# Fox attention logits from split float32r query and key halves, made by ACT and Pool while attention runs

A Trainium2 kernel in raw Bass, reviewed for correctness before it was run.

## The reference

~~~python
import jax, jax.numpy as jnp
from jax import lax
import numpy as np
D_MODEL = 1024
BATCH = 1
SEQ = 512
DEPTH = 2
CHUNK = 64
Q_BLOCK = 128
MLA_HEADS = 8
MLA_NOPE = 64
MLA_ROPE = 32
MLA_V = 64
Q_LORA = 384
KV_LORA = 256
ROPE_THETA = 10000.0
FOX_HEADS = 8
FOX_HEAD_DIM = 64
CONV_CHANNELS = 512
CONV_WIDTH = 31
FFN_HIDDEN = -(-8 * D_MODEL // (3 * 256)) * 256
N_BRANCHES = 3
RMS_EPS = 1e-6
LN_EPS = 1e-5
IN_SIZES = (
    Q_LORA,
    KV_LORA,
    MLA_ROPE,
    FOX_HEADS * FOX_HEAD_DIM,
    FOX_HEADS * FOX_HEAD_DIM,
    FOX_HEADS * FOX_HEAD_DIM,
    FOX_HEADS,
    2 * CONV_CHANNELS,
    N_BRANCHES * D_MODEL,
)
IN_WIDTH = int(sum(IN_SIZES))
IN_SPLITS = [int(v) for v in np.cumsum(IN_SIZES)[:-1]]
kernel_name = "hybrid_mla_fox_conformer_gated"
def rmsnorm(x, g):
    xf = x.astype(jnp.float32)
    y = xf * lax.rsqrt(jnp.mean(xf * xf, axis=-1, keepdims=True) + RMS_EPS)
    return (y * g.astype(jnp.float32)).astype(x.dtype)
def layernorm(x, g, b):
    xf = x.astype(jnp.float32)
    mu = jnp.mean(xf, axis=-1, keepdims=True)
    var = jnp.mean(jnp.square(xf - mu), axis=-1, keepdims=True)
    y = (xf - mu) * lax.rsqrt(var + LN_EPS)
    return (y * g.astype(jnp.float32) + b.astype(jnp.float32)).astype(x.dtype)
def apply_rope(x, cos, sin):
    half = x.shape[-1] // 2
    x1 = x[..., :half].astype(jnp.float32)
    x2 = x[..., half:].astype(jnp.float32)
    return jnp.concatenate([x1 * cos - x2 * sin, x2 * cos + x1 * sin], axis=-1).astype(x.dtype)
def block_attention(q, k, v, scale, diag_mask, cum=None):
    S = q.shape[2]
    outs = []
    for q0 in range(0, S, Q_BLOCK):
        q1 = q0 + Q_BLOCK
        s = jnp.einsum('bhqd,bhkd->bhqk', q[:, :, q0:q1], k[:, :, :q1]).astype(jnp.float32) * scale
        if cum is not None:
            s = s + cum[:, :, q0:q1, None] - cum[:, :, None, :q1]
        mask = jnp.concatenate([jnp.ones((Q_BLOCK, q0), dtype=bool), diag_mask], axis=1)
        s = jnp.where(mask, s, -jnp.inf)
        p = jax.nn.softmax(s, axis=-1).astype(v.dtype)
        outs.append(jnp.einsum('bhqk,bhkd->bhqd', p, v[:, :, :q1]))
    return jnp.concatenate(outs, axis=2)
def causal_depthwise_conv(u, w, b):
    y = lax.conv_general_dilated(
        u, w[:, None, :], window_strides=(1,), padding=[(CONV_WIDTH - 1, 0)],
        dimension_numbers=('NWC', 'WIO', 'NWC'), feature_group_count=u.shape[-1])
    return y + b
def setup_inputs(seed: int = 0) -> dict:
    key = jax.random.key(seed)
    ks = jax.random.split(key, 24)
    f32 = jnp.float32
    L = DEPTH
    def nrm(k, shape, fan_in, scale=1.0):
        return jax.random.normal(k, shape, f32) * (scale * fan_in ** -0.5)
    def gain(k, shape):
        return 1.0 + 0.05 * jax.random.normal(k, shape, f32)
    out_scale = (2.0 * DEPTH) ** -0.5
    x = jax.random.normal(ks[0], (BATCH, SEQ, D_MODEL), f32)
    positions = (jax.random.randint(ks[1], (BATCH, 1), 0, 4096, dtype=jnp.int32)
                 + jnp.arange(SEQ, dtype=jnp.int32)[None, :])
    b_forget = (jnp.linspace(1.0, 6.0, FOX_HEADS, dtype=f32)[None, :]
                + 0.1 * jax.random.normal(ks[10], (L, FOX_HEADS), f32))
    return {
        "x": x,
        "positions": positions,
        "norm_mix_g": gain(ks[2], (L, D_MODEL)),
        "w_in": nrm(ks[3], (L, D_MODEL, IN_WIDTH), D_MODEL),
        "b_gate": 0.01 * jax.random.normal(ks[4], (L, N_BRANCHES * D_MODEL), f32),
        "q_norm_g": gain(ks[5], (L, Q_LORA)),
        "w_uq": nrm(ks[6], (L, Q_LORA, MLA_HEADS * (MLA_NOPE + MLA_ROPE)), Q_LORA),
        "kv_norm_g": gain(ks[7], (L, KV_LORA)),
        "w_ukv": nrm(ks[8], (L, KV_LORA, MLA_HEADS * (MLA_NOPE + MLA_V)), KV_LORA),
        "b_forget": b_forget,
        "dw_kernel": nrm(ks[11], (L, CONV_WIDTH, CONV_CHANNELS), CONV_WIDTH),
        "dw_bias": 0.01 * jax.random.normal(ks[12], (L, CONV_CHANNELS), f32),
        "conv_ln_g": gain(ks[13], (L, CONV_CHANNELS)),
        "conv_ln_b": 0.01 * jax.random.normal(ks[14], (L, CONV_CHANNELS), f32),
        "w_bo_a": nrm(ks[15], (L, MLA_HEADS * MLA_V, D_MODEL), MLA_HEADS * MLA_V),
        "w_bo_b": nrm(ks[16], (L, FOX_HEADS * FOX_HEAD_DIM, D_MODEL), FOX_HEADS * FOX_HEAD_DIM),
        "w_bo_c": nrm(ks[17], (L, CONV_CHANNELS, D_MODEL), CONV_CHANNELS),
        "w_out": nrm(ks[18], (L, D_MODEL, D_MODEL), D_MODEL, out_scale),
        "norm_ffn_g": gain(ks[19], (L, D_MODEL)),
        "w_ffn_gate": nrm(ks[20], (L, D_MODEL, FFN_HIDDEN), D_MODEL),
        "w_ffn_up": nrm(ks[21], (L, D_MODEL, FFN_HIDDEN), D_MODEL),
        "w_ffn_down": nrm(ks[22], (L, FFN_HIDDEN, D_MODEL), FFN_HIDDEN, out_scale),
        "final_norm_g": gain(ks[23], (D_MODEL,)),
    }
def reference(x, positions, norm_mix_g, w_in, b_gate, q_norm_g, w_uq, kv_norm_g, w_ukv,
              b_forget, dw_kernel, dw_bias, conv_ln_g, conv_ln_b, w_bo_a, w_bo_b, w_bo_c,
              w_out, norm_ffn_g, w_ffn_gate, w_ffn_up, w_ffn_down, final_norm_g):
    B, S, _ = x.shape
    inv_freq = 1.0 / (ROPE_THETA ** (jnp.arange(0, MLA_ROPE, 2, dtype=jnp.float32) / MLA_ROPE))
    ang = positions.astype(jnp.float32)[..., None] * inv_freq
    cos, sin = jnp.cos(ang), jnp.sin(ang)
    idx = jnp.arange(Q_BLOCK)
    chunk_mask = (idx[:, None] // CHUNK) >= (idx[None, :] // CHUNK)
    frame_mask = idx[:, None] >= idx[None, :]
    mla_scale = (MLA_NOPE + MLA_ROPE) ** -0.5
    fox_scale = FOX_HEAD_DIM ** -0.5
    for l in range(DEPTH):
        h = rmsnorm(x, norm_mix_g[l])
        proj = jnp.einsum('bsd,dn->bsn', h, w_in[l])
        (c_q, c_kv, k_r, q_b, k_b, v_b, f_logit, conv_in, gate_logit) = jnp.split(proj, IN_SPLITS, axis=-1)
        q_a = (rmsnorm(c_q, q_norm_g[l]) @ w_uq[l]).reshape(B, S, MLA_HEADS, MLA_NOPE + MLA_ROPE)
        q_rope = apply_rope(q_a[..., MLA_NOPE:], cos[:, :, None, :], sin[:, :, None, :])
        kv = (rmsnorm(c_kv, kv_norm_g[l]) @ w_ukv[l]).reshape(B, S, MLA_HEADS, MLA_NOPE + MLA_V)
        k_rope = apply_rope(k_r, cos, sin)
        k_rope = jnp.broadcast_to(k_rope[:, :, None, :], (B, S, MLA_HEADS, MLA_ROPE))
        qa = jnp.concatenate([q_a[..., :MLA_NOPE], q_rope], axis=-1).transpose(0, 2, 1, 3)
        ka = jnp.concatenate([kv[..., :MLA_NOPE], k_rope], axis=-1).transpose(0, 2, 1, 3)
        va = kv[..., MLA_NOPE:].transpose(0, 2, 1, 3)
        o_a = block_attention(qa, ka, va, mla_scale, chunk_mask)
        o_a = o_a.transpose(0, 2, 1, 3).reshape(B, S, MLA_HEADS * MLA_V) @ w_bo_a[l]
        log_f = jax.nn.log_sigmoid(f_logit.astype(jnp.float32) + b_forget[l].astype(jnp.float32))
        cum = jnp.cumsum(log_f, axis=1).transpose(0, 2, 1)
        qf = q_b.reshape(B, S, FOX_HEADS, FOX_HEAD_DIM).transpose(0, 2, 1, 3)
        kf = k_b.reshape(B, S, FOX_HEADS, FOX_HEAD_DIM).transpose(0, 2, 1, 3)
        vf = v_b.reshape(B, S, FOX_HEADS, FOX_HEAD_DIM).transpose(0, 2, 1, 3)
        o_b = block_attention(qf, kf, vf, fox_scale, frame_mask, cum)
        o_b = o_b.transpose(0, 2, 1, 3).reshape(B, S, FOX_HEADS * FOX_HEAD_DIM) @ w_bo_b[l]
        u = conv_in[..., :CONV_CHANNELS] * jax.nn.sigmoid(conv_in[..., CONV_CHANNELS:])
        u = causal_depthwise_conv(u, dw_kernel[l], dw_bias[l])
        u = jax.nn.silu(layernorm(u, conv_ln_g[l], conv_ln_b[l]))
        o_c = u @ w_bo_c[l]
        g = jax.nn.sigmoid(gate_logit + b_gate[l])
        g_a, g_b, g_c = jnp.split(g, N_BRANCHES, axis=-1)
        y = g_a * o_a + g_b * o_b + g_c * o_c
        x = x + y @ w_out[l]
        h = rmsnorm(x, norm_ffn_g[l])
        ff = jax.nn.silu(h @ w_ffn_gate[l]) * (h @ w_ffn_up[l])
        x = x + ff @ w_ffn_down[l]
    return rmsnorm(x, final_norm_g)
_drawn_inputs = setup_inputs
def setup_inputs(seed=0):
    import zlib
    import numpy as np
    out = dict(_drawn_inputs(seed))
    spreads = {}
    factors = {'norm_mix_g': 3.176,
     'b_gate': 8.0,
     'q_norm_g': 8.0,
     'kv_norm_g': 8.0,
     'dw_bias': 8.0,
     'conv_ln_g': 3.938,
     'conv_ln_b': 8.0}
    for name, (base, spread) in spreads.items():
        noise = np.random.default_rng([zlib.crc32(name.encode()), seed]).standard_normal(out[name].shape)
        drawn = base * np.exp(spread * noise) if base else spread * noise
        out[name] = __import__('jax').numpy.asarray(drawn.astype(out[name].dtype))
    for name, factor in factors.items():
        out[name] = (out[name] * factor).astype(out[name].dtype)
    return out
~~~

## The kernel before

This version passed the check below.

Parts that the change does not touch are left out, as marked.

~~~python
from contextlib import ExitStack, contextmanager
import numpy as np
import concourse.bass as bass
from concourse import mybir
F32 = mybir.dt.float32
F32R = mybir.dt.float32r
BF16 = mybir.dt.bfloat16
I32 = mybir.dt.int32
ALU = mybir.AluOpType
ACT = mybir.ActivationFunctionType
AX_X = mybir.AxisListType.X
P = 128
DEPTH, D, T = 2, 1024, 512
DT = D // P
TT = T // P
Q_LORA, KV_LORA = 384, 256
NOPE, ROPE, VDIM, HEADS = 64, 32, 64, 8
PAIRS = HEADS // 2
CONV, TAPS = 512, 31
CT = CONV // P
FFN = 2816
FT = FFN // P
THETA = 10000.0
RMS_EPS, LN_EPS = 1e-6, 1e-5
MLA_SCALE = (NOPE + ROPE) ** -0.5
FOX_SCALE = NOPE ** -0.5
CHUNK_MASK = 64
MASKED = -1e30
C_Q = 0
C_KV = C_Q + Q_LORA
C_KR = C_KV + KV_LORA
C_QB = C_KR + ROPE
C_KB = C_QB + HEADS * NOPE
C_VB = C_KB + HEADS * NOPE
C_F = C_VB + HEADS * NOPE
C_CONV = C_F + HEADS
C_GATE = C_CONV + 2 * CONV
IN_WIDTH = C_GATE + 3 * D
PARAMS = (("norm_mix_g", 8), ("norm_ffn_g", 8), ("b_gate", 24), ("q_norm_g", 3), ("kv_norm_g", 2), ("dw_bias", 4),
          ("conv_ln_g", 4), ("conv_ln_b", 4))
R_MIX, R_FFN, R_BG, R_Q, R_KV, R_DWB, R_LNG, R_LNB = (sum(n for _, n in PARAMS[:i]) for i in range(8))
ROWS = sum(n for _, n in PARAMS)
G_ROWS = [DEPTH * sum(n for _, n in PARAMS[:i]) + (DT if i else 0) for i in range(8)]
PARAM_ROWS = DEPTH * ROWS + DT
MISC = ROPE + HEADS
CONV_CH, LAT_CH, UP_CH, QKV_CH, MERGE_CH, OUT_CH, FFN_CH, DOWN_CH = 8, 8, 8, 12, 48, 8, 44, 24
CHUNKS = CONV_CH + LAT_CH + UP_CH + QKV_CH + MERGE_CH + OUT_CH + FFN_CH + DOWN_CH
FRONT = 6
FAST = (FT - FRONT) // 2
PRODUCTS = 7
FAST_LOOPS = 2
SPLITS = CHUNKS + 2 * FRONT + PRODUCTS * FAST - FFN_CH
TILES = 8 + 6 + 14 + 12 + 48 + 8 + 2 * FRONT + 8
EVENTS = 8 + 8 + 15 + 12 + 48 + 8 + 2 * FRONT + PRODUCTS * FAST + 24
EVACS = TILES - 10
UP_COPIES = 10
BANKS = 4
SCORE_BANKS = 3
STEPS = 2 * HEADS * TT
RAW, SPLIT = 4, 2
DOWN_K = (6, 8, 8)
DOWN_AT = (0, 6, 14)
RAW_CREDIT, EVAC_CREDIT, EXP_CREDIT, TURN_CREDIT, O_CREDIT, STD_CREDIT = RAW, BANKS, SCORE_BANKS, 2, 1, 1
PART_CREDIT, HALF_CREDIT = 10, 3
CONV_TAPS = (0, 0, 1, 1, 2, 2, 1, 0)
UP_TAPS = (0, 0, 1, 1, 0, 3, 1, 1)
LN_TURNS = 3
PASS2_TURNS = D // P // 2
CENTRE = ((), (0, 1), (2, 3), ())
SWISH = ((), (0, 1), (2, 3), ())
OC_LOW = ((), (0,), (1, 2), (3,))
FEED = ("v0", "q0", "k0", "v1", "q1", "k1", "v2", "q2", "k2", "v3", "q3", "k3", "g0", "g1", "g2", "g3", "g4", "g5")
FEED_STEPS = (4, 3, 3, 4, 3, 4, 3, 4, 3, 3, 4, 3, 4, 3, 4, 3, 4, 3)
FEED_END = [sum(FEED_STEPS[:n + 1]) - 1 for n in range(len(FEED))]
FEED_UNITS = [u for n in FEED_STEPS for u in {3: (3, 3, 2), 4: (2, 2, 2, 2)}[n]] + [3, 3]
GATES_AHEAD = 3
V_TURN_STEPS = {12: 0, 20: 1, 28: 2, 36: 3}
PASS1 = [(3, c) for c in range(4)] + [(j, c) for j in range(GATES_AHEAD) for c in (2, 3)] + [(j, c) for j in range(4, 8) for c in range(4)]
PASS1_TAPS = [3, 3, 2, 2] + [1] * 5 + [2, 5, 3, 1, 0]
STEP_TAPS = [1 + (g % 3 == 1) for g in range(62)] + [1, 1]
TAP_LIST = [(0, k) for k in range(sum(CONV_TAPS) + sum(UP_TAPS))]
TAP_LIST += [(c, k) for k in range(TAPS) for c in (1, 2, 3, 0) if (c, k) not in TAP_LIST]
STEP_TAPS[61] += CT * TAPS - sum(CONV_TAPS) - sum(UP_TAPS) - sum(PASS1_TAPS) - sum(STEP_TAPS)
assert min(STEP_TAPS) >= 0 and sum(FEED_UNITS) == 8 * len(FEED) + 6 and FEED_END[-1] == 61
P_AT = (0, P, 3 * P, 6 * P)
FOX_ORDER = ((0, 0, 0), (1, 0, P), (0, 3, 2 * P), (1, 3, 6 * P), (0, 1, 10 * P), (1, 1, 0), (0, 2, 2 * P), (1, 2, 5 * P))
CUM_ROWS = 32 + HEADS
CUM_HI = ROPE
P_T_STEP = 3 * P
P_T_SIZE = 3 * P_T_STEP + T
CHUNK_LIST = (
    [(1024, None, 1, 1)] * 2 + [(512, None, 1, 1)] * 2 + [(1024, None, 1, 1)] * 2 + [(4 * MISC, None, 1, 2)] * 2
    + [(1024, None, 1, 1)] * 8
    + [(384, None, 1, 3)] * 2 + [(768, None, 2, 3)] * 2 + [(512, None, 2, 2)] * 2 + [(512, None, 1, 1), (512, None, TT, 1)]
    + [(1024, None, 1, 1)] * 12
    + [(1024, None, 1, 1)] * (2 * GATES_AHEAD) + [(1024 if c < 2 else 512, None, 1, 1) for _, c in PASS1]
    + [(1024, None, 1, 1), (512, None, 1, 1)] * 8
# ... lines 98 to 102 left out
RING_COUNTS = [16 * sum(c[3] for c in CHUNK_LIST[i::RAW]) for i in range(RAW)]
SQUARES, FEEDS = 5 + CT + 2 * DT, 5 + CT + DT + DT + FT + DT
LAT_AT = {2: (0, 1), 3: (2,), 4: (3, 4)}
LAST = (len(PASS1) + 16 + 8 + 2 * FRONT + 8) % BANKS
SUMS = (LAST + 1) % BANKS
UP_TILES = (1, 1, 2, 2, 2, 2, 0, TT)
UP_EVENTS = (1, 1, 2, 2, 2, 2, 1, TT)
HALVES = [(i + ROPE // 2) % ROPE for i in range(ROPE)]
MISC_AT = [16 * sum(c[3] for c in CHUNK_LIST[i % RAW:i + 1:RAW]) for i in (6, 7)]
LAT, CONVS, UP, QKV, MERGE, MERGE2, OUT, FF, DOWN = 0, 8, 16, 24, 36, 68, 84, 92, 136
F_HOME = FT - DOWN_K[0]
W_SLOT = (0, 1, 2, 0, 1, 2, 3)
RAW_G2, RAW_G1, RAW_U1, RAW_U2 = 0, 1, 2, 3
LO_G2, LO_U2, LO_S3, LO_S4, LO_U1, LO_S1, LO_S2 = 4, 5, 6, 7, 1, 2, 3
FAST_AT = FF + 2 * FRONT
SUM_BASE = 4 * FAST
HALF_ORDER = ("t0", "t1", "t2", "t3", "b11", "b21", "b22")
LATE = ()
T_LOWS = {8: (0, 1), 9: (2, 3)}
H_NORM_AT, T_SUMS_AT = 4, 6
HALF_AT = {name: n + 1 for n, name in enumerate(HALF_ORDER)}
HALVES_MADE = len(HALF_ORDER)
RAW_FAST = [16 * sum(c[3] for c in CHUNK_LIST[s:FAST_AT + s + 1:RAW]) for s in range(RAW)]
HALF = T // 2
LAST_CH = len(DOWN_K)
X_BLOCKS = 4
WARM = (8, 4)
X_TILES = DT // X_BLOCKS
X_COPIES = (4, 5, 3, 2, 6, 7)
X_EARLY = 2
OWN = 1 + 1 + 4 + 2 + STEPS + DT + 1 + 1
TWO_PI = 2 * np.pi
ROUND = 1.5 * 2.0 ** 23
PI_PARTS = (6.28125, 4058 / 2.0 ** 21, 3.0199160e-7)
PI_DOWN = 3.1415925
def split_views(kind, size, to, of):
    return [(to[:, 0:size], of[:, 0:size])]
def step_of(g):
# ... lines 141 to 173 left out
def trunk(nc, dram, out):
    KB = 1024
# ... lines 176 to 219 left out
    neg_max = sb("neg_max", [P, 4])
    row_sum = sb("row_sum", [P, 4])
    row_inv = sb("row_inv", [P, 4])
    std_col = sb("std_col", [P, TT])
    rstd_col = sb("rstd_col", [P, TT])
    cum_x = sb("cum_x", [P, T], F32R)
    r0 = free[0]
    free[0] += 91 * KB
    assert free[0] <= nc.sbuf_usable_end, free[0] - nc.sbuf_usable_end
    head_col = sb("head_col", [P, PAIRS])
    q_t = at("q_t", r0, [P, HEADS, T])
    k_t = at("k_t", r0 + 16 * KB, [P, HEADS, T])
    v_n = at("v_n", r0 + 32 * KB, [P, TT, HEADS * VDIM])
    oa_hi = at("oa_hi", r0 + 40 * KB, [P, PAIRS, T], F32R)
    oa_lo = at("oa_lo", r0 + 48 * KB, [P, PAIRS, T], F32R)
    ob_hi = at("ob_hi", r0 + 56 * KB, [P, PAIRS, T], F32R)
    ob_lo = at("ob_lo", r0 + 64 * KB, [P, PAIRS, T], F32R)
    p_b = at("p_b", r0 + 85 * KB, [P, 12 * P])
    p_t = [at(f"p_t{e}", r0 + 72 * KB + 4 * e * P_T_SIZE, [P, TT * P_T_STEP + 3 * P]) for e in range(2)]
    o_raw = at("o_raw", tmp_off + 4 * KB, [P, T])
    c_hi = at("c_hi", r0 + 40 * KB, [P, 5, T], F32R)
    c_lo = at("c_lo", r0 + 50 * KB, [P, 5, T], F32R)
    rstd_q = at("rstd_q", r0 + 60 * KB, [P, T])
    rstd_kv = at("rstd_kv", r0 + 62 * KB, [P, T])
    lat_sq = [at(f"lat_sq{i}", r0 + (64 + 2 * i) * KB, [P, T]) for i in range(2)]
# ... lines 245 to 300 left out
    with ExitStack() as ctx:
        bank = [ctx.enter_context(nc.psum_tensor(f"bank{i}", [P, 512], F32)) for i in range(8)]
# ... lines 303 to 305 left out
        def sem(name):
            return ctx.enter_context(nc.semaphore(name))
# ... lines 308 to 325 left out
        std_ready = sem("std_ready")
        rstd_ready = sem("rstd_ready")
        sig_done = sem("sig_done")
        act_own = sem("act_own")
        dve_own = sem("dve_own")
        forget_z = sem("forget_z")
        forget_l = sem("forget_l")
        cum_ready = sem("cum_ready")
        cum_zero = sem("cum_zero")
        cum_hi = sem("cum_hi")
        cum_low = sem("cum_low")
        cum_put = sem("cum_put")
        kr_ready = sem("kr_ready")
        misc_half = sem("misc_half")
        misc_ready = sem("misc_ready")
        kr_put = sem("kr_put")
        vt_done = sem("vt_done")
        v_ready = sem("v_ready")
        mask_zero = sem("mask_zero")
        mask_put = sem("mask_put")
        score_done = sem("score_done")
        max_ready = sem("max_ready")
        exp_done = sem("exp_done")
        norm_done = sem("norm_done")
        turn_done = sem("turn_done")
# ... lines 351 to 400 left out
        f_home = lambda n: f_hi[:, (n + F_HOME) % FT, :]
        def passed(eng):
            eng.sem_inc(wait_held, 1)
        block = ctx.enter_context(nc.Block())
        @block.sync
        def _(sp):
            n = [0]
            freed, summed = Count(), Count()
            def load(*parts, free=None):
                slot = n[0] % RAW
                if free is None:
# ... lines 412 to 520 left out
        def _(pool):
# ... lines 522 to 524 left out
            def clear(acc):
                nc.gpsimd.memset(acc[:], 0.0).then_inc(acc_zero, 1)
                pool.wait_ge(acc_zero, zero.add())
            def first_square():
                pool.wait_ge(sq_ready, sq.add())
                pool.sem_inc(sq_added, 1)
                pool.wait_ge(sq_added, sq.value)
            def add_square(acc, ring, i):
                pool.wait_ge(sq_ready, sq.add())
                nc.gpsimd.tensor_tensor(acc[:], acc[:], ring[i % 2][:], ALU.add).then_inc(sq_added, 1)
                pool.wait_ge(sq_added, sq.value)
            def pair_low(pair):
                hi_out, lo_out = (oa_hi, ob_hi)[pair // PAIRS], (oa_lo, ob_lo)[pair // PAIRS]
                pool.wait_ge(o_hi_done, ohi.add())
                nc.gpsimd.tensor_tensor(lo_out[:, pair % PAIRS, :], o_raw[:], hi_out[:, pair % PAIRS, :].bitcast(F32),
                                        ALU.subtract).then_inc(o_lo_done, 1)
                pool.wait_ge(o_lo_done, ol.add())
                passed(pool)
            for s, credit in ((lo_done, RAW_CREDIT), (evac_done, EVAC_CREDIT), (exp_done, EXP_CREDIT), (part_out, PART_CREDIT), (half_out, HALF_CREDIT),
                              (turn_out, TURN_CREDIT), (o_hi_done, O_CREDIT), (o_lo_done, O_CREDIT), (std_ready, STD_CREDIT),
                              (sq_ready, DT), (sq_added, DT)):
                pool.sem_inc(s, credit)
            nc.gpsimd.memset(ones[:], 1.0).then_inc(zero_ok, 1)
            nc.gpsimd.memset(eps_t[:, 0:1], RMS_EPS).then_inc(zero_ok, 1)
            nc.gpsimd.memset(eps_t[:, 1:2], LN_EPS).then_inc(zero_ok, 1)
            nc.gpsimd.memset(eps_t[:, 2:3], RMS_EPS / MLA_SCALE ** 2).then_inc(zero_ok, 1)
            nc.gpsimd.memset(u_pad[:, :, 0:TAPS - 1], 0.0).then_inc(zero_ok, 1)
            for l in layers([(sq, SQUARES), (zero, 2), (stat, 6), (pv, HEADS),
                                      (evac, EVACS), (fed, FEEDS), (ohi, HEADS), (ol, HEADS), (own, 2), (fz, 1), (rt, 2)]):
                pool.wait_ge(stat_done, stat.add())
                passed(pool)
                if l:
                    nc.gpsimd.memset(u_pad[:, :, 0:TAPS - 1], 0.0).then_inc(zero_ok, 1)
                first_square()
                for j in range(1, 3):
# ... lines 560 to 563 left out
                F = slice(ROPE, MISC)
                evac.add(6)
                pool.wait_ge(misc_ready, l + 1)
                passed(pool)
                nc.gpsimd.tensor_scalar(key_a[F, :], misc_t[F, :], b_l[F, :], 0.0, ALU.add, ALU.min).then_inc(forget_m, 1)
                nc.gpsimd.tensor_scalar(misc_t[F, :], misc_t[F, :], b_l[F, :], None, ALU.add).then_inc(pool_own, 1)
                pool.wait_ge(forget_m, fz.add())
                passed(pool)
                nc.gpsimd.tensor_scalar(f_sum[F, :], key_a[F, :], 2.0, None, ALU.mult).then_inc(pool_own, 1)
                pool.wait_ge(pool_own, own.add(2))
                nc.gpsimd.tensor_tensor(f_sum[F, :], f_sum[F, :], misc_t[F, :], ALU.subtract).then_inc(forget_z, 1)
                pool.wait_ge(forget_z, fz.value)
                M = slice(NOPE + ROPE, NOPE + ROPE + TT)
                if l == 0:
                    pool.wait_ge(trig, 2)
                    pool.wait_ge(const_ok, 3)
                nc.gpsimd.memset(q_t[M, :, :], 0.0).then_inc(mask_zero, 1)
                nc.gpsimd.memset(k_t[M, :, :], 0.0).then_inc(mask_zero, 1)
                pool.wait_ge(mask_zero, 2 * (l + 1))
                half = ones[M, 0:CHUNK_MASK].unsqueeze(1).broadcast_to([TT, HEADS, CHUNK_MASK])
                for b in range(TT):
                    mine = ident[M, NOPE + ROPE + b:NOPE + ROPE + b + 1]
                    first, second = b * P, b * P + CHUNK_MASK
                    nc.gpsimd.tensor_scalar(q_t[M, :, first:first + CHUNK_MASK], half, mine, None, ALU.mult).then_inc(mask_put, 1)
                    nc.gpsimd.tensor_scalar(k_t[M, :, second:second + CHUNK_MASK], half, mine, MASKED, ALU.mult, ALU.mult).then_inc(mask_put, 1)
                pool.wait_ge(mask_put, 2 * TT * (l + 1))
                if l == 0:
                    nc.gpsimd.tensor_scalar(cum_x[:], ident[:].unsqueeze(1).broadcast_to([P, TT, P]), 0.0, None, ALU.mult).then_inc(cum_zero, 1)
                    pool.wait_ge(cum_zero, 1)
                    nc.gpsimd.memset(head_col[:], 0.0).then_inc(cum_zero, 1)
                    pool.wait_ge(cum_zero, 2)
                    for n in range(4):
                        first = 32 * n + n // 2
                        nc.gpsimd.tensor_copy(head_col[32 * n:32 * n + HEADS, :],
                                              ident[32 * n:32 * n + HEADS, first:first + HEADS:2]).then_inc(cum_zero, 1)
                        pool.wait_ge(cum_zero, 3 + n)
                evac.add(CONV_CH + 2)
                for g in range(HEADS):
                    if g % 4 == 0:
                        pool.wait_ge(rope_turned, rt.add())
                    rows = slice(ROPE * (g % 4), ROPE * (g % 4 + 1))
                    nc.gpsimd.tensor_tensor(q_t[NOPE:NOPE + ROPE, g, :], rope_t[rows, g // 4 * 2, :],
                                            rope_t[rows, g // 4 * 2 + 1, :], ALU.add).then_inc(rope_put, 1)
                evac.add(12)
                for pair in range(2 * PAIRS):
                    if pair:
                        pair_low(pair - 1)
                    if pair == 1:
                        pool.wait_ge(cum_hi, 2 * (l + 1))
                        passed(pool)
                        nc.gpsimd.tensor_tensor(cum_x[32 - CUM_HI:32 - CUM_HI + HEADS, :], f_sum[F, :], cum_x[F, :].bitcast(F32),
                                                ALU.subtract).then_inc(cum_low, 1)
                        pool.wait_ge(cum_low, l + 1)
                pair_low(2 * PAIRS - 1)
                pv.add(HEADS)
                first_square()
                for j in range(1, CT):
                    add_square(ln_acc, ln_sq, j)
                stat.add(2)
                pool.wait_ge(feed_lo, fed.add(5 + CT))
                passed(pool)
                clear(x_acc)
# ... lines 626 to 636 left out
        def _(act):
# ... lines 638 to 651 left out
            def last_split(n):
                i = DOWN + DOWN_CH - LAST_CH + n
                size, dmas = CHUNK_LIST[i][0], CHUNK_LIST[i][3]
                act.wait_ge(raw_ready[i % RAW], rr[i % RAW].add(16 * dmas))
                nc.scalar.copy(last_hi[:, n * 1024:n * 1024 + size], raw[i % RAW][:, 0:size]).then_inc(hi_done, 1)
            def feed(src, gain, hi, sq, i, first=False):
                nc.scalar.activation(hi, src, ACT.Copy, scale=gain).then_inc(feed_hi, 1)
# ... lines 659 to 674 left out
            def first_rstd():
                act.wait_ge(stat_done, stat.add())
                nc.scalar.copy(rstd_x[:], stat_bank[:]).then_inc(std_ready, 1)
            def first_tables():
                act.wait_ge(par_turned, 2)
                nc.scalar.copy(params[:, DEPTH * DT:PARAM_ROWS], o_bank[:, DEPTH * DT:PARAM_ROWS])
                nc.scalar.copy(dwk[:], o_bank[:, P:P + CT * DEPTH * TAPS].rearrange("p (c k) -> p c k", c=CT)).then_inc(par_ok, 1)
            def angle_tables():
                act.wait_ge(angles, 2)
                nc.scalar.activation(cos_t[:], tmp[2][:], ACT.Sin).then_inc(trig, 1)
                nc.scalar.activation(sin_t[:], tmp[3][:], ACT.Sin, scale=const_sb[:, 3 * P + 1:3 * P + 2]).then_inc(trig, 1)
            def exp_table():
                nc.scalar.activation(exp_sink[:], eps_t[:, 0:1], ACT.Exp)
            def attention(l):
                F = slice(ROPE, MISC)
                def turn(g):
                    act.wait_ge(turn_done, tn.add())
                    if g % 8 == 0:
                        if g:
                            act.wait_ge(pv_done, pv.value)
                        pv.add()
                    _, e, q, _ = step_of(g)
                    to = p_t[e][:, q * P:q * P + (q + 1) * P_T_STEP].rearrange("p (k c) -> p k c", c=P_T_STEP)[:, :, 0:P]
                    nc.scalar.copy(to, t_bank[g % 2][:, 0:(q + 1) * P].rearrange("p (k q) -> p k q", q=P)).then_inc(turn_out, 1)
                def pair_out(pair):
                    hi_out = (oa_hi, ob_hi)[pair // PAIRS]
                    act.wait_ge(pv_done, ohi.add())
                    act.wait_ge(o_lo_done, olo.value)
                    olo.add()
                    nc.scalar.copy(o_raw[:], o_bank[:])
                    nc.scalar.copy(hi_out[:, pair % PAIRS, :], o_bank[:]).then_inc(o_hi_done, 1)
                def weights(ended):
                    for n in ended:
                        split(QKV + n + 2)
                        evac.add()
                for g in range(0, STEPS, 2):
# ... lines 711 to 715 left out
                        weights(ended)
                    for step in (g, g + 1):
                        act.wait_ge(max_ready, mx.add())
                        _, _, q, p_at = step_of(step)
                        w = (q + 1) * P
                        nc.scalar.activation(p_b[:, p_at:p_at + w], s_bank[score_slot(step)][:, 0:w], ACT.Exp,
                                             bias=neg_max[:, step % 4:step % 4 + 1],
                                             accum_out=row_sum[:, step % 4:step % 4 + 1]).then_inc(exp_done, 1)
                    if g < STEPS - 2:
                        weights(ended)
                    if g % 8 == 4 and g > 8:
                        pair_out(g // 8 - 1)
                    if g == 10:
                        act.wait_ge(cum_ready, l + 1)
                        for e in range(2):
                            nc.scalar.copy(cum_x[64 * e + CUM_HI:64 * e + CUM_HI + HEADS, :], f_sum[F, :]).then_inc(cum_hi, 1)
                    if g == 14:
                        nc.scalar.copy(head_of[:], head_col[:].unsqueeze(2).broadcast_to([P, PAIRS, P])).then_inc(cum_put, 1)
                    if g == 18:
                        act.wait_ge(cum_low, l + 1)
                        nc.scalar.copy(cum_x[96 - CUM_HI:96 - CUM_HI + HEADS, :], cum_x[32 - CUM_HI:32 - CUM_HI + HEADS, :].bitcast(F32)).then_inc(cum_put, 1)
                    if g - 4 in V_TURN_STEPS:
                        act.wait_ge(vt_done, vt.add())
                        v = V_TURN_STEPS[g - 4]
                        nc.scalar.copy(v_n[:, :, v * P:(v + 1) * P],
# ... lines 741 to 757 left out
            act.wait_ge(par_turned, 1)
            nc.scalar.copy(params[:, 0:DEPTH * DT], s_bank[0][:, 0:DEPTH * DT]).then_inc(par_ok, 1)
            act.wait_ge(par_ok, 1)
            def first_split(c):
                act.wait_ge(raw_ready[c], rr[c].add(16))
                nc.scalar.copy(w_hi[c][:], raw[c][:]).then_inc(hi_done, 1)
            first_split(0)
            for j in range(DT):
                act.wait_ge(x_turned, j + 1)
                nc.scalar.activation(h_hi[:, j, :], x_bank[j][:], ACT.Copy, scale=params[:, j:j + 1]).then_inc(feed_hi, 1)
                if j == 3:
                    for early in range(X_EARLY):
                        act.wait_ge(feed_lo, early + 1)
                        nc.scalar.copy(x_t[:, early, :], x_bank[early][:]).then_inc(x_early, 1)
                if j == 5:
                    first_split(1)
# ... lines 774 to 777 left out
            for l in layers([(ev, EVENTS), (evac, EVACS), (sqa, SQUARES), (stat, 6), (own, 1), (lr, 5), (mt, EVENTS), (olo, HEADS), (vt, PAIRS),
# ... lines 779 to 782 left out
                for c in range(LAT_CH):
# ... lines 784 to 797 left out
                    if c in (0, 1, 3, 4, 5):
                        act.wait_ge(evac_done, evac.add())
                        act.wait_ge(sq_added, sqa.value - 1)
                        sqa.add()
# ... lines 802 to 805 left out
                    if c == 7:
                        nc.scalar.copy(misc_b[0:MISC, :], s_bank[(LAST * l + 5) % BANKS][64:64 + MISC, :]).then_inc(misc_half, 1)
                        root(kv_std, KV_LORA, 0)
                        if l == 0:
                            angle_tables()
                evac.add()
                for c in range(CONV_CH):
                    split(CONVS + c + 2)
                    evac.add()
                    if c % 2 == 0:
                        act.wait_ge(evac_done, evac.value)
                        nc.scalar.activation(tmp[1][:], tmp[0][:], ACT.Sigmoid).then_inc(sig_done, 1)
                    if c == 1:
# ... lines 819 to 822 left out
                    for j in LAT_AT.get(c - 1, ()):
                        act.wait_ge(lat_ready, lr.add())
                        nc.scalar.copy(c_hi[:, j, :], c_raw[:, j, :]).then_inc(feed_hi, 1)
                    if 3 <= c < 7:
                        if c == 3:
# ... lines 828 to 831 left out
                for c in range(UP_CH):
                    for m in range(UP_TILES[c]):
# ... lines 834 to 851 left out
                        else:
                            act.wait_ge(mm_done, mt.add())
                            nc.scalar.copy(v_n[:, m, :], b[:]).then_inc(evac_act, 1)
                    if c == 6:
                        mt.add()
# ... lines 857 to 1007 left out
                for i in range(2):
                    for c in range(12):
# ... lines 1010 to 1020 left out
                        if c % 3 == 2:
                            act.wait_ge(evac_done, evac.add())
                            j = i * 4 + c // 3
                            if not last:
# ... lines 1025 to 1030 left out
                        if last and i == 1 and c == 2:
                            act.wait_ge(out_turned, TT)
                            for t in range(TT):
                                nc.scalar.copy(tmp[t][:], bank[TT + t][:]).then_inc(out_copied, 1)
            for half in range(2):
                cols = slice(half * HALF, (half + 1) * HALF)
                two = slice(2 * half, 2 * half + 2)
                act.wait_ge(evac_done, evac.add())
                if half == 0:
                    act.wait_ge(sq_added, sqa.value - 1)
# ... lines 1041 to 1048 left out
        def _(dve):
# ... lines 1050 to 1070 left out
            def misc_weights(l, part):
# ... lines 1072 to 1075 left out
                by = params[:, l * DT + 4 * part:l * DT + 4 * part + 4].unsqueeze(2).broadcast_to([P, 4, MISC])
                nc.vector.tensor_tensor(to, of, by, ALU.mult).then_inc(lo_done, 1)
            def last_split(n):
                i = DOWN + DOWN_CH - LAST_CH + n
                at_n = slice(n * 1024, n * 1024 + CHUNK_LIST[i][0])
                dve.wait_ge(hi_done, hi.add())
                nc.vector.tensor_tensor(last_lo[:, at_n], raw[i % RAW][:, 0:CHUNK_LIST[i][0]], last_hi[:, at_n].bitcast(F32),
                                        ALU.subtract).then_inc(lo_done, 1)
            tiles = [0]
            def tile_ready():
                dve.wait_ge(mm_done, mm.add())
                tiles[0] += 1
                return (tiles[0] - 1) % BANKS
            def evacuated(ins):
                ins.then_inc(evac_done, 1)
                out_n.add()
            def evacuated_here():
                dve.wait_ge(evac_done, out_n.value)
            def scaled(to, b, by, rows=slice(0, P), scale=None):
                if scale is None:
                    return nc.vector.tensor_tensor(to, s_bank[b][rows, :], by[rows, :], ALU.mult)
# ... lines 1097 to 1130 left out
            def attention():
# ... lines 1132 to 1137 left out
                    nc.vector.tensor_scalar(p, p, row_inv[:, n:n + 1], None, ALU.mult).then_inc(norm_done, 1)
                def put(name):
                    dve.wait_ge(mm_done, mm.add())
                    kind, pair = name[0], int(name[1])
                    from_bank = feed_bank[FEED.index(name) % 2]
                    if kind == "g":
                        evacuated(nc.vector.tensor_tensor(q_t[:, pair, :], from_bank[:], rstd_x[:], ALU.mult))
                    elif kind == "v":
                        if pair >= 2:
                            dve.wait_ge(vt_done, vt.value + (pair - 1))
                        evacuated(nc.vector.tensor_tensor(tmp[pair % 2][:], from_bank[:], rstd_x[:], ALU.mult))
                    elif kind == "q":
                        evacuated(nc.vector.scalar_tensor_tensor(q_t[:, 2 * pair, :], from_bank[:], FOX_SCALE, rstd_x[:], ALU.mult, ALU.mult))
                    else:
                        evacuated(nc.vector.tensor_tensor(k_t[:, 2 * pair, :], from_bank[:], rstd_x[:], ALU.mult))
                def fill(taps):
                    for _ in range(taps):
                        tap(*next(taps_left))
                for g in range(0, STEPS, 2):
                    ended = [n for n, end in enumerate(FEED_END) if g - 4 <= end < g - 2]
                    taps = STEP_TAPS[g] + STEP_TAPS[g + 1]
                    for step in (g, g + 1):
                        n, q = step % 4, step_of(step)[2]
                        dve.wait_ge(score_done, score.add())
                        nc.vector.tensor_reduce(neg_max[:, n:n + 1], s_bank[score_slot(step)][:, 0:(q + 1) * P], AX_X, ALU.max,
                                                negate=True).then_inc(max_ready, 1)
                    for n in ended:
                        put(FEED[n])
# ... lines 1166 to 1186 left out
            def first_split(i):
                dve.wait_ge(hi_done, hi.add())
                nc.vector.tensor_tensor(w_lo[i][:], raw[i][:], w_hi[i][:].bitcast(F32), ALU.subtract).then_inc(lo_done, 1)
            copied = iter(X_COPIES)
            def copy_x():
# ... lines 1192 to 1246 left out
            for l in layers([(hi, SPLITS - 2), (mm, EVENTS), (out_n, EVACS), (own, OWN), (taps, CT * TAPS), (sig, 4 + 24 + FRONT),
# ... lines 1248 to 1255 left out
                for c in range(LAT_CH):
# ... lines 1257 to 1266 left out
                    elif c == 7:
# ... lines 1268 to 1271 left out
                        evacuated_here()
                        nc.vector.tensor_tensor(misc_t[0:MISC, :], misc_t[0:MISC, :], rstd_x[0:MISC, :], ALU.mult).then_inc(misc_ready, 1)
                    else:
                        mm.add()
# ... lines 1276 to 1288 left out
                F = slice(ROPE, MISC)
# ... lines 1290 to 1609 left out
        def _(pe):
# ... lines 1611 to 1614 left out
            part, half = Count(PART_CREDIT), Count(HALF_CREDIT)
            def products(bank_t, rows, slot, cols, m, k_tiles, rhs, k0, first, last, fresh, first_x, half_read=False):
                for k in range(k_tiles):
                    if first_x and k in (2, 4):
# ... lines 1619 to 1628 left out
                return ins
            def chunk(i, rhs, tiles=1, k_tiles=DT, cols=P, k0=0, first=True, last=True, rows=P, fresh=False,
                      bank_free=None, first_x=False, half_read=False):
                pe.wait_ge(lo_done, lo.add())
                for m in range(tiles):
                    if first:
                        if bank_free:
                            bank_free(m)
                        else:
                            pe.wait_ge(evac_done, ev.add())
                        nt[0] += 1
                    products(s_bank[(nt[0] - 1) % BANKS], rows, i % SPLIT, cols, m, k_tiles, rhs, k0, first, last,
                             fresh and m == 0, first_x, half_read).then_inc(mm_done, 1)
            h = lambda k: (h_hi[:, k, :], h_lo[:, k, :])
            def misc_chunk(i, part):
                pe.wait_ge(lo_done, lo.add())
                if part == 0:
                    pe.wait_ge(x_ready, len(X_COPIES))
                    pe.wait_ge(x_early, X_EARLY)
                    pe.wait_ge(evac_done, ev.add())
                    nt[0] += 1
                for k in range(4):
# ... lines 1651 to 1656 left out
            def statistic(src, n_sq):
                pe.wait_ge(sq_added, sqa.add(n_sq))
                pe.wait_ge(std_ready, std.value)
                nc.tensor.matmul(stat_bank[:], ones[:], src[:], start=True, stop=True).then_inc(stat_done, 1)
                std.add()
            def value_chunk(i, k, bank_free):
# ... lines 1663 to 1676 left out
            def attention(l, rhs):
                fed = ev.value + EVAC_CREDIT
                units = [(n, k) for n in range(len(FEED) + 1) for k in range(DT)]
                def latent_logits(g):
                    _, e, q, _ = step_of(g)
                    head, rows, w = 2 * (g // 8) + e, NOPE + ROPE + TT, (q + 1) * P
                    pe.wait_ge(exp_done, ex.add())
                    nc.tensor.matmul(s_bank[score_slot(g)][:, 0:w], q_t[0:rows, head, q * P:w], k_t[0:rows, head, 0:w],
                                     start=True, stop=True).then_inc(score_done, 1)
                def fox_logits(g):
                    pair, q = g // 8 - PAIRS, step_of(g)[2]
                    if g % 8 == 0:
                        pe.wait_ge(evac_done, fed + FEED.index(f"k{pair}") + 1)
                    if g == STEPS // 2:
                        pe.wait_ge(cum_put, 2 * (l + 1))
                    ex.add()
                    pe.wait_ge(exp_done, ex.add())
                    w = (q + 1) * P
                    b = [s_bank[score_slot(g + e)] for e in range(2)]
                    for e in range(2):
                        rows = slice(NOPE * e, NOPE * (e + 1))
                        nc.tensor.matmul(b[e][:, 0:w], q_t[rows, 2 * pair, q * P:w], k_t[rows, 2 * pair, 0:w], start=True, stop=True)
                    for e in range(2):
                        rows = slice(64 * e, 64 * e + CUM_ROWS)
                        nc.tensor.matmul(b[e][:, 0:w], head_of[rows, pair, :], cum_x[rows, 0:w], start=False, stop=True, skip_group_check=True)
                    for e in range(2):
                        nc.tensor.matmul(b[e][:, q * P:w], ident_b[:], mask_b[:], start=False, stop=True,
                                         skip_group_check=True).then_inc(score_done, 1)
                def logits(g):
                    if g < STEPS // 2:
                        latent_logits(g)
                        latent_logits(g + 1)
                    else:
                        fox_logits(g)
                def unit():
                    n, k = units.pop(0)
                    bank_t = feed_bank[n % 2] if n < len(FEED) else s_bank[0]
                    if k == 0:
# ... lines 1715 to 1717 left out
                        if n == len(FEED):
                            pe.wait_ge(exp_done, ex.value + 1)
                        pe.wait_ge(evac_done, fed + max(n - 1, 0))
                        ev.add()
                    w = slice(k * P, (k + 1) * P)
# ... lines 1723 to 1737 left out
                def turn_fox_values(v):
                    pe.wait_ge(evac_done, fed + FEED.index(f"v{v}") + 1)
                    pe.wait_ge(o_hi_done, pairs_in.value)
                    vr.add()
                    for t in range(TT):
                        ins = nc.tensor.transpose(o_bank[:, t * P:(t + 1) * P], tmp[v % 2][:, t * P:(t + 1) * P], ident[:])
                    ins.then_inc(vt_done, 1)
                def values(pair, ago):
                    pe.wait_ge(o_hi_done, pairs_in.value)
                    pairs_in.add()
# ... lines 1748 to 1756 left out
                pe.wait_ge(const_ok, 3)
                pe.wait_ge(evac_done, ev.value + EVAC_CREDIT)
                pe.wait_ge(evac_act, ea.value - 1)
                pe.wait_ge(rope_put, rp.add(HEADS))
# ... lines 1761 to 1792 left out
            def turn_params():
                pe.wait_ge(in_par, 16 * len(PARAMS))
                pe.wait_ge(x_ready, 4)
                nc.tensor.transpose(o_bank[:, 0:PARAM_ROWS], par_rows[0:PARAM_ROWS, :], ident[0:PARAM_ROWS, 0:PARAM_ROWS])
                pe.wait_ge(in_dw, 16)
                R = DEPTH * TAPS
# ... lines 1799 to 1807 left out
            pe.wait_ge(in_mix, 16)
            nc.tensor.transpose(s_bank[0][:, 0:DEPTH * DT], par_rows[0:DEPTH * DT, :], ident[0:DEPTH * DT, 0:DEPTH * DT]).then_inc(par_turned, 1)
            warm(WARM[1])
            turn_x(0)
# ... lines 1812 to 2001 left out
def kernel(**inputs):
# ... lines 2003 to 2026 left out
    for name, a in arrays.items():
        dram[name[3:]] = nc.dram_tensor(name, a.shape, mybir.dt.from_np(a.dtype), kind="ExternalInput").ap()
    out = nc.dram_tensor("out_x", (T, D), F32, kind="ExternalOutput").ap()
# ... lines 2030 to 2033 left out
~~~

## The change

The Fox query–key product used plain float32 matmuls. This version splits each pair's queries and keys into a rounded float32r high half and a float32r remainder, and sums three faster products (hi·hi, lo·hi, hi·lo) in PSUM. DVE puts the raw value in the odd head slot, ACT copies the high half into the even slot, and Pool subtracts in place so that the odd slot becomes the low half. All of this reuses query and key slots that the latent heads have finished with, so no new SBUF is needed.

~~~diff
--- before.py
+++ after.py
@@ -73,16 +73,19 @@
 FEED_STEPS = (4, 3, 3, 4, 3, 4, 3, 4, 3, 3, 4, 3, 4, 3, 4, 3, 4, 3)
 FEED_END = [sum(FEED_STEPS[:n + 1]) - 1 for n in range(len(FEED))]
 FEED_UNITS = [u for n in FEED_STEPS for u in {3: (3, 3, 2), 4: (2, 2, 2, 2)}[n]] + [3, 3]
 GATES_AHEAD = 3
+HI_LATER = 2
 V_TURN_STEPS = {12: 0, 20: 1, 28: 2, 36: 3}
 PASS1 = [(3, c) for c in range(4)] + [(j, c) for j in range(GATES_AHEAD) for c in (2, 3)] + [(j, c) for j in range(4, 8) for c in range(4)]
 PASS1_TAPS = [3, 3, 2, 2] + [1] * 5 + [2, 5, 3, 1, 0]
 STEP_TAPS = [1 + (g % 3 == 1) for g in range(62)] + [1, 1]
 TAP_LIST = [(0, k) for k in range(sum(CONV_TAPS) + sum(UP_TAPS))]
 TAP_LIST += [(c, k) for k in range(TAPS) for c in (1, 2, 3, 0) if (c, k) not in TAP_LIST]
 STEP_TAPS[61] += CT * TAPS - sum(CONV_TAPS) - sum(UP_TAPS) - sum(PASS1_TAPS) - sum(STEP_TAPS)
 assert min(STEP_TAPS) >= 0 and sum(FEED_UNITS) == 8 * len(FEED) + 6 and FEED_END[-1] == 61
+FOX_PARTS = [n for n, name in enumerate(FEED) if name[0] in "qk"]
+FOX_HI_STEP = {n: FEED_END[n] // 2 * 2 + 4 + HI_LATER for n in FOX_PARTS}
 P_AT = (0, P, 3 * P, 6 * P)
 FOX_ORDER = ((0, 0, 0), (1, 0, P), (0, 3, 2 * P), (1, 3, 6 * P), (0, 1, 10 * P), (1, 1, 0), (0, 2, 2 * P), (1, 2, 5 * P))
 CUM_ROWS = 32 + HEADS
 CUM_HI = ROPE
@@ -228,8 +231,10 @@
     assert free[0] <= nc.sbuf_usable_end, free[0] - nc.sbuf_usable_end
     head_col = sb("head_col", [P, PAIRS])
     q_t = at("q_t", r0, [P, HEADS, T])
     k_t = at("k_t", r0 + 16 * KB, [P, HEADS, T])
+    q_fox = at("q_fox", r0, [P, HEADS, T], F32R)
+    k_fox = at("k_fox", r0 + 16 * KB, [P, HEADS, T], F32R)
     v_n = at("v_n", r0 + 32 * KB, [P, TT, HEADS * VDIM])
     oa_hi = at("oa_hi", r0 + 40 * KB, [P, PAIRS, T], F32R)
     oa_lo = at("oa_lo", r0 + 48 * KB, [P, PAIRS, T], F32R)
     ob_hi = at("ob_hi", r0 + 56 * KB, [P, PAIRS, T], F32R)
@@ -334,8 +339,10 @@
         cum_zero = sem("cum_zero")
         cum_hi = sem("cum_hi")
         cum_low = sem("cum_low")
         cum_put = sem("cum_put")
+        fox_hi = sem("fox_hi")
+        fox_lo = sem("fox_lo")
         kr_ready = sem("kr_ready")
         misc_half = sem("misc_half")
         misc_ready = sem("misc_ready")
         kr_put = sem("kr_put")
@@ -539,8 +546,16 @@
                 nc.gpsimd.tensor_tensor(lo_out[:, pair % PAIRS, :], o_raw[:], hi_out[:, pair % PAIRS, :].bitcast(F32),
                                         ALU.subtract).then_inc(o_lo_done, 1)
                 pool.wait_ge(o_lo_done, ol.add())
                 passed(pool)
+            def fox_low(l, part):
+                name = FEED[FOX_PARTS[part]]
+                raw_of, halves = ((q_t, q_fox), (k_t, k_fox))[name[0] == "k"]
+                pair = int(name[1])
+                pool.wait_ge(fox_hi, 2 * PAIRS * l + part + 1)
+                passed(pool)
+                nc.gpsimd.tensor_tensor(halves[:, 2 * pair + 1, :], raw_of[:, 2 * pair + 1, :], halves[:, 2 * pair, :].bitcast(F32),
+                                        ALU.subtract).then_inc(fox_lo, 1)
             for s, credit in ((lo_done, RAW_CREDIT), (evac_done, EVAC_CREDIT), (exp_done, EXP_CREDIT), (part_out, PART_CREDIT), (half_out, HALF_CREDIT),
                               (turn_out, TURN_CREDIT), (o_hi_done, O_CREDIT), (o_lo_done, O_CREDIT), (std_ready, STD_CREDIT),
                               (sq_ready, DT), (sq_added, DT)):
                 pool.sem_inc(s, credit)
@@ -604,11 +619,15 @@
                     rows = slice(ROPE * (g % 4), ROPE * (g % 4 + 1))
                     nc.gpsimd.tensor_tensor(q_t[NOPE:NOPE + ROPE, g, :], rope_t[rows, g // 4 * 2, :],
                                             rope_t[rows, g // 4 * 2 + 1, :], ALU.add).then_inc(rope_put, 1)
                 evac.add(12)
+                parts = 0
                 for pair in range(2 * PAIRS):
                     if pair:
                         pair_low(pair - 1)
+                    while parts < len(FOX_PARTS) and FOX_HI_STEP[FOX_PARTS[parts]] < 8 * pair + 12:
+                        fox_low(l, parts)
+                        parts += 1
                     if pair == 1:
                         pool.wait_ge(cum_hi, 2 * (l + 1))
                         passed(pool)
                         nc.gpsimd.tensor_tensor(cum_x[32 - CUM_HI:32 - CUM_HI + HEADS, :], f_sum[F, :], cum_x[F, :].bitcast(F32),
@@ -686,8 +705,14 @@
             def exp_table():
                 nc.scalar.activation(exp_sink[:], eps_t[:, 0:1], ACT.Exp)
             def attention(l):
                 F = slice(ROPE, MISC)
+                fed = evac.value
+                def fox_high(n):
+                    of, to = ((q_t, q_fox), (k_t, k_fox))[FEED[n][0] == "k"]
+                    pair = int(FEED[n][1])
+                    act.wait_ge(evac_done, fed + n + 1)
+                    nc.scalar.copy(to[:, 2 * pair, :], of[:, 2 * pair + 1, :]).then_inc(fox_hi, 1)
                 def turn(g):
                     act.wait_ge(turn_done, tn.add())
                     if g % 8 == 0:
                         if g:
@@ -724,8 +749,11 @@
                     if g < STEPS - 2:
                         weights(ended)
                     if g % 8 == 4 and g > 8:
                         pair_out(g // 8 - 1)
+                    for n in FOX_PARTS:
+                        if FOX_HI_STEP[n] == g:
+                            fox_high(n)
                     if g == 10:
                         act.wait_ge(cum_ready, l + 1)
                         for e in range(2):
                             nc.scalar.copy(cum_x[64 * e + CUM_HI:64 * e + CUM_HI + HEADS, :], f_sum[F, :]).then_inc(cum_hi, 1)
@@ -1146,11 +1174,11 @@
                         if pair >= 2:
                             dve.wait_ge(vt_done, vt.value + (pair - 1))
                         evacuated(nc.vector.tensor_tensor(tmp[pair % 2][:], from_bank[:], rstd_x[:], ALU.mult))
                     elif kind == "q":
-                        evacuated(nc.vector.scalar_tensor_tensor(q_t[:, 2 * pair, :], from_bank[:], FOX_SCALE, rstd_x[:], ALU.mult, ALU.mult))
+                        evacuated(nc.vector.scalar_tensor_tensor(q_t[:, 2 * pair + 1, :], from_bank[:], FOX_SCALE, rstd_x[:], ALU.mult, ALU.mult))
                     else:
-                        evacuated(nc.vector.tensor_tensor(k_t[:, 2 * pair, :], from_bank[:], rstd_x[:], ALU.mult))
+                        evacuated(nc.vector.tensor_tensor(k_t[:, 2 * pair + 1, :], from_bank[:], rstd_x[:], ALU.mult))
                 def fill(taps):
                     for _ in range(taps):
                         tap(*next(taps_left))
                 for g in range(0, STEPS, 2):
@@ -1685,18 +1713,20 @@
                                      start=True, stop=True).then_inc(score_done, 1)
                 def fox_logits(g):
                     pair, q = g // 8 - PAIRS, step_of(g)[2]
                     if g % 8 == 0:
-                        pe.wait_ge(evac_done, fed + FEED.index(f"k{pair}") + 1)
+                        pe.wait_ge(fox_lo, 2 * PAIRS * l + 2 * (pair + 1))
                     if g == STEPS // 2:
                         pe.wait_ge(cum_put, 2 * (l + 1))
                     ex.add()
                     pe.wait_ge(exp_done, ex.add())
                     w = (q + 1) * P
                     b = [s_bank[score_slot(g + e)] for e in range(2)]
-                    for e in range(2):
-                        rows = slice(NOPE * e, NOPE * (e + 1))
-                        nc.tensor.matmul(b[e][:, 0:w], q_t[rows, 2 * pair, q * P:w], k_t[rows, 2 * pair, 0:w], start=True, stop=True)
+                    for p, (a, c) in enumerate(((0, 0), (1, 0), (0, 1))):
+                        for e in range(2):
+                            rows = slice(NOPE * e, NOPE * (e + 1))
+                            nc.tensor.matmul(b[e][:, 0:w], q_fox[rows, 2 * pair + a, q * P:w], k_fox[rows, 2 * pair + c, 0:w],
+                                             start=(p == 0), stop=True, skip_group_check=True)
                     for e in range(2):
                         rows = slice(64 * e, 64 * e + CUM_ROWS)
                         nc.tensor.matmul(b[e][:, 0:w], head_of[rows, pair, :], cum_x[rows, 0:w], start=False, stop=True, skip_group_check=True)
                     for e in range(2):
~~~

## The check

The check is the build for the chip, then a run in the instruction-level simulator with its race detector on. The run must end, and the outputs must be finite and agree with the reference within bounds. The ways it can end:

A. it passes
B. a data race: two accesses to the same memory (SBUF, PSUM or DRAM) that nothing orders, a PSUM bank conflict among them
C. a semaphore race: a wait that different increments can meet, or an increment or clear that is not ordered with a wait and can change what the wait sees
D. deadlock or hang: instructions wait on each other for ever, whether the build finds the cycle, the simulator stops, or the run times out
E. NaN or inf turns up in an output or on the way
F. wrong values: finite, but they differ from the reference by more than the check allows
G. a read of memory that was never written or still holds another tile's data, or an access out of bounds
H. the build refuses the kernel: no space, an operand or instruction that the hardware rules do not allow, or a check of the builder such as low-precision accumulation
I. the chip stops the program with an error

## The review, before the run

**Schedule.** `FEED_END` is 3, 6, 9, 13, 16, 20, 23, 27, 30, 33, 37, 40, 44, 47, 51, 54, 58, 61.
- DVE puts q0, k0, q1, k1, q2, k2, q3, k3 at steps 10, 12, 20, 24, 30, 34, 40, 44.
- `FOX_HI_STEP` is 12, 14, 22, 26, 32, 36, 42, 46. All are even and below 64, so each is hit once.

**Slots reused in flight.** Latent heads 2p and 2p+1 are read at steps 8p to 8p+7.
- The raw writes to slots 1, 3, 5, 7 come at step 10, 20, 30, 40 or later. DVE has by then waited on `score_done` for that step.
- ACT's writes to the even slots come two steps after the put. They follow a `max_ready` wait that itself follows `score_done`.
- Both are ordered after PE's last latent read.

**Gates over the halves.** Gates g0 to g5 land in `q_t[:, 0..5, :]`, odd slots included, and those now hold live low halves.
- The gate puts are at steps 48, 50, 54, 58, 62 and after the loop.
- Fox pairs 0, 1, 2 read slots 0–1, 2–3, 4–5 at steps 32–39, 40–47, 48–55.
- Each put has waited for scores past those steps. This was the likeliest race, and it is closed.

**ACT's read of the raw value.** `act.wait_ge(evac_done, fed + n + 1)` uses `fed = evac.value`, taken before `weights` adds to it.
- ACT's count must include the credit and all earlier evacuations. The conv code's `act.wait_ge(evac_done, evac.value)` before reading `tmp[0]` shows that it carries the credit.
- The additions in the up-projection loop are in omitted lines, so this place deserves the least trust.
- The put is also two steps back on DVE, before the reduction whose `max_ready` ACT has already met. A correct count therefore never stalls there.

**Pool.** `fox_low` waits for `2 * PAIRS * l + part + 1`. ACT gives eight increments per layer, in the same order as `FOX_PARTS`.
- The subtraction is in place and elementwise. It reads float32 and writes float32r, like the existing `pair_low`.
- ACT has read the raw slot before `fox_hi` rises.

**Semaphore on PE.** The wait is `2 * PAIRS * l + 2 * (pair + 1)`: 2, 4, 6, 8, then 10 to 16.
- Only Pool raises `fox_lo`, in program order.
- It also carries ACT's high halves, because Pool waited on `fox_hi`.
- Pool does not wait for its own `fox_lo`, but no later Pool instruction depends on the result without passing through PE.

**Deadlock.** Pool's bound `< 8 * pair + 12` places q0, k0 in trip 1; q1, k1 in trip 2; q2 in trip 3; k2, q3 in trip 4; k3 in trip 5.
- `pair_out(pair)` runs on ACT at step 8·pair+12, so each `fox_low` needs only ACT work before that `pair_out`. The strict inequality is right, because `pair_out` precedes `fox_high` at an equal step.
- In trip 1, `cum_low` now comes after ACT step 14, and ACT waits for it only at step 18.
- PE needs the fourth pair's halves at step 56. ACT makes the last at 46, and Pool reaches it after `pair_low(4)`, which follows ACT step 44.
- No cycle was found.

**PSUM.** Only `p == 0` starts, once in each of two different banks. The later products, the cumulative term and the mask accumulate.
- Row halves 0–63 and 64–127 keep separate banks until the full-height mask matmul, as before.
- `score_done` still sits on the last matmul of each bank.

**Operands and numerics.** Both operands are float32r tensors whose every writer through those handles is float32r.
- Both halves are fully written on 128 partitions and 512 columns.
- The index pairs give hi·hi, lo·hi, hi·lo. The dropped lo·lo term is second order. `FOX_SCALE` is applied before the split.

**Next layer.** Pool's memset of the mask rows follows the last `o_hi_done`, and so follows all PE reads of the halves. Two more semaphores look affordable.

Chances: A 86%, B 4%, C 2%, D 3%, E 0.5%, F 2%, G 0.5%, H 1.5%, I 0.5%.

Forecast: A.

## The result

The version failed with a data race.

~~~text
RaceCondition: Serialization hazard (Pool instruction with Q7 core 2 reading SBUF partitions 32-47 then Pool instruction with Q7 core 0 reading SBUF partitions 32-47): the earlier instruction is Pool instruction #44 and engine Pool is only synchronized with Pool instructions through #42 when the current instruction issues; two Q7 cores both reading, or both writing, the same 16 SBUF partitions at the same time can corrupt data and hang the Pool engine (seen on trn2 hardware). Make the Pool engine wait for the earlier instruction's completion before it issues the current one.
Earlier instruction:
I-1283 :  PL TensorTensor out=[dt.float32r@k_fox_99_set+512:[[4096, 128], [1, 512]]] in=[dt.float32@k_t_97_set+512:[[4096, 128], [1, 512]], dt.float32@k_fox_99_set:[[4096, 128], [1, 512]]] op=AluOpType.subtract  update:S[fox_lo]++1
Current instruction:
I-1286 :  PL TensorTensor out=[dt.float32r@cum_x_94_set:[[512, 8], [1, 512]]] in=[dt.float32@f_sum_122_set+16384:[[512, 8], [1, 512]], dt.float32@cum_x_94_set+16384:[[512, 8], [1, 512]]] op=AluOpType.subtract  update:S[cum_low]++1
~~~

## The repair

A later version passed the same check. Against the failing version:

~~~diff
--- before.py
+++ after.py
@@ -549,18 +549,20 @@
                 passed(pool)
             def fox_low(l, part):
                 name = FEED[FOX_PARTS[part]]
                 raw_of, halves = ((q_t, q_fox), (k_t, k_fox))[name[0] == "k"]
                 pair = int(name[1])
                 pool.wait_ge(fox_hi, 2 * PAIRS * l + part + 1)
                 passed(pool)
                 nc.gpsimd.tensor_tensor(halves[:, 2 * pair + 1, :], raw_of[:, 2 * pair + 1, :], halves[:, 2 * pair, :].bitcast(F32),
                                         ALU.subtract).then_inc(fox_lo, 1)
+                pool.wait_ge(fox_lo, 2 * PAIRS * l + part + 1)
+                passed(pool)
             for s, credit in ((lo_done, RAW_CREDIT), (evac_done, EVAC_CREDIT), (exp_done, EXP_CREDIT), (part_out, PART_CREDIT), (half_out, HALF_CREDIT),
                               (turn_out, TURN_CREDIT), (o_hi_done, O_CREDIT), (o_lo_done, O_CREDIT), (std_ready, STD_CREDIT),
                               (sq_ready, DT), (sq_added, DT)):
                 pool.sem_inc(s, credit)
             nc.gpsimd.memset(ones[:], 1.0).then_inc(zero_ok, 1)
             nc.gpsimd.memset(eps_t[:, 0:1], RMS_EPS).then_inc(zero_ok, 1)
             nc.gpsimd.memset(eps_t[:, 1:2], LN_EPS).then_inc(zero_ok, 1)
             nc.gpsimd.memset(eps_t[:, 2:3], RMS_EPS / MLA_SCALE ** 2).then_inc(zero_ok, 1)
             nc.gpsimd.memset(u_pad[:, :, 0:TAPS - 1], 0.0).then_inc(zero_ok, 1)
~~~

## Why

**The fault.** The new `fox_low` issues a Pool subtraction, `.then_inc(fox_lo, 1)`, and returns without waiting for it. In trip `pair == 1` the code runs `pair_low(0)`, then `fox_low` for q0 and k0, then the old block that ends in `cum_low`.

The two instructions named in the message map onto these lines.
- The earlier one writes `k_fox` at offset 512, which is slot 1. With `2 * pair + 1` that means pair 0, so it is the k0 part. It covers all 128 partitions, so Q7 core 2 reads partitions 32–47.
- The current one is the `cum_low` subtraction. `CUM_HI = ROPE = 32`, so it writes `cum_x[0:8]`. `F = slice(ROPE, MISC)` is 32 to 40, so it reads `f_sum[32:40]` and `cum_x[32:40]`. The printed offset 16384 is 32 × 512. The message attributes its read of partitions 32–47 to core 0.

The layer is the first. The printed Pool instructions of layer 0 alone already pass 44 before layer 1 begins. They come to 29 up to and including `pair_low(0)`, then eight `fox_low`, one `cum_low` and seven more `pair_low`.

**Why nothing orders them.** The last Pool self-wait is `pool.wait_ge(o_lo_done, ol.add())` in `pair_low(0)`. That fits "synchronized with Pool instructions through #42", with q0 as #43 and k0 as #44.

Waits on two other semaphores follow before `cum_low`, and neither semaphore helps.
- `fox_hi` is raised by ACT and says nothing of Pool's own completion.
- `cum_hi` is raised by ACT at `g == 10`, before the `fox_high` copies at steps 12 and 14. It is already met when Pool arrives, and no path leads to it from `fox_lo`.

Core 0 may therefore finish its share of the k0 subtraction and start `cum_low`, reading 32–47 while core 2 still reads there.

The Trainium skill's "GPSIMD Engine Reference" states that a Q7 core goes on to the next Pool instruction once its own share is done, and that successive Pool instructions do not hold the cores together.

No bytes are contested. The earlier instruction touches key slots and the later one `f_sum` and `cum_x`. The hazard lies in two cores reading the same 16 partitions.

The version before was safe because `cum_low` directly followed `pair_low(0)` and its wait.

**The repair.** It adds `pool.wait_ge(fox_lo, 2 * PAIRS * l + part + 1)` after each subtraction. Only Pool raises `fox_lo`, once per part and eight times per layer, so for k0 in layer 0 the value is 2. It is met only when all cores have finished. This cures the fault, because Pool cannot issue `cum_low` while core 2 is still in the subtraction. It adds no wait on another engine, hence no new cycle.

For the reported pair, only the wait after k0 matters. The one after q0 is covered by it, since each core takes its work in order. The waits after the other six parts precede no partition-shifted Pool instruction before the next `pair_low` wait. A version with only the k0 wait was not run.

**Not settled.** The `passed(pool)` after the new wait follows the house pattern, but nothing shown says whether it is needed. The lines between `clear(x_acc)` and the ACT block are left out, so Pool work there cannot be judged. The repaired version passed, so the split products, PSUM flags and other semaphore counts had no part in the failure.

## On a chip

Possibly yes: the tool message says two Q7 cores reading the same 16 partitions at once can corrupt data and hang the Pool engine, "seen on trn2 hardware". The Trainium skill's "GPSIMD Engine Reference" confirms that cores run ahead of each other and describes stale reads across cores, but not this read-against-read form, so the harm itself rests on the message. No chip run of this kernel is shown.

## The review in hindsight

The review reached the right line and dismissed it: "Pool does not wait for its own `fox_lo`, but no later Pool instruction depends on the result without passing through PE." It assumed that Pool instructions need ordering only where one uses another's data. It did not ask which Q7 core reads which partitions.

It had also noted the new neighbour, "In trip 1, `cum_low` now comes after ACT step 14", but treated that only as a deadlock question.

Two things in the code pointed to the fault. First, `cum_low` shifts partitions: it writes rows 0–7 and reads `F`, rows 32–39, so core 0 reads where core 2 works. Second, the neighbouring `pair_low` waits for its own subtraction with `pool.wait_ge(o_lo_done, ol.add())`, while `fox_low`, inserted between that wait and `cum_low`, has no such wait. Tracing `cum_hi` back to ACT step 10 would have shown that it cannot stand in for the missing wait.

The review's claims on slot reuse, the gates, the PE waits, PSUM and deadlock agree with the repaired version passing with those lines unchanged.

## What to carry to other kernels

When a Pool instruction is inserted into an existing Pool sequence, look at it and at the Pool instructions around it for operands that start on different partitions, and work out which Q7 core touches which block of 16. If a different core served that block in an earlier Pool instruction that Pool has not yet waited for, both cores reading it or both writing it, Pool needs a wait that covers that instruction's completion, or an explicit drain, even when the two share no bytes and the clash is between two reads. A wait on another engine's semaphore counts only if that increment is itself ordered after the completion of the Pool instruction in question.
